# A change to a kernel

A Trainium2 kernel in raw Bass. Each change is traced through the code before it is run; then its result is given, and at the end why.

## The inputs

From the reference program:

~~~python
D_MODEL = 2048
BATCH = 1
SEQ = 256
DEPTH = 1
DEC_BATCH = 8
DEC_SEQ = 1
PAST_LEN = 2048
PAGE_SIZE = 128
D_CONV = D_MODEL // 2
CONV_W = 3
N_HEADS = 8
DK = D_MODEL // 32
DV = 2 * DK
QK_W = N_HEADS * 2 * DK
V_W = N_HEADS * DV
ROT_DIM = DK // 4
ROPE_THETA = 500000.0
N_MEM = 256
MEM_HEADS = 4
MEM_HD = D_MODEL // 8
CROSS_W = MEM_HEADS * MEM_HD
N_BRANCH = 3
N_KEYS = 128
N_EXPERTS = N_KEYS * N_KEYS
PEER_HEADS = 8
PEER_TOPK = 16
D_KEY = 256
Q_BLOCK = 128
PEER_BLOCK = 128
EPS = 1e-6
NEG_INF = -1e30
IN_WIDTHS = (D_CONV, D_CONV, D_CONV, QK_W, QK_W, V_W, CROSS_W, N_BRANCH * D_MODEL)
IN_COLS = sum(IN_WIDTHS)
SPLIT_POINTS = tuple(int(s) for s in np.cumsum(IN_WIDTHS)[:-1])
kernel_name = "hybrid_conv_diffattn_mem_peer_step"
~~~

The reference program's inputs, by name, type and shape:

~~~text
x_prompt: float32 [1, 256, 2048]
x_sample: float32 [8, 1, 2048]
mem_prompt: float32 [1, 256, 2048]
cache_k: float32 [1, 160, 128, 8, 128]
cache_v: float32 [1, 160, 128, 8, 128]
page_table: int32 [8, 16]
state_conv: float32 [1, 8, 2, 1024]
cache_mem_k: float32 [1, 8, 256, 4, 256]
cache_mem_v: float32 [1, 8, 256, 4, 256]
norm1_w: float32 [1, 2048]
w_in: float32 [1, 2048, 13312]
conv_w: float32 [1, 3, 1024]
q_norm_w: float32 [1, 64]
k_norm_w: float32 [1, 64]
lambda_q1: float32 [1, 64]
lambda_k1: float32 [1, 64]
lambda_q2: float32 [1, 64]
lambda_k2: float32 [1, 64]
subln_w: float32 [1, 128]
mem_norm_w: float32 [1, 2048]
w_mem_kv: float32 [1, 2048, 2048]
mq_norm_w: float32 [1, 256]
mk_norm_w: float32 [1, 256]
w_conv_out: float32 [1, 1024, 2048]
w_diff_out: float32 [1, 1024, 2048]
w_cross_out: float32 [1, 1024, 2048]
w_o: float32 [1, 2048, 2048]
norm2_w: float32 [1, 2048]
w_peer_q: float32 [1, 2048, 2048]
sub_keys: float32 [1, 2, 128, 128]
peer_u: float32 [1, 16384, 2048]
peer_v: float32 [1, 16384, 2048]
~~~

## The kernel

This version passes the check below. Parts that the changes do not touch are left out, as marked.

~~~python
from contextlib import ExitStack, contextmanager
import numpy as np
import concourse.bass as bass
from concourse import mybir
F32 = mybir.dt.float32
I32 = mybir.dt.int32
U32 = mybir.dt.uint32
ALU = mybir.AluOpType
ACT = mybir.ActivationFunctionType
X = mybir.AxisListType.X
ds = bass.ds
P = 128
D = 2048
KC = D // P
TP, TS = 256, 8
NT = TP + TS
DC = D // 2
BC = DC // P
HEADS, DK, DV = 8, 64, 128
MH, MD, NM = 4, 256, 256
PAGES, PAGE = 16, 128
POOL_PAGES = 160
NKEY, PH, TOPK = 128, 8, 16
# ... lines 24 to 26 left out
BLK = 256
NR = 2
TILES = [(0, P), (P, P), (TP, TS)]
class Steps:
    def __init__(self, eng, sem):
        self.eng, self.sem, self.base, self.k = eng, sem, 0, 0
    def run(self, ins):
        ins.then_inc(self.sem, 1)
        self.k += 1
    def settle(self):
        self.eng.wait_ge(self.sem, self.base + self.k)
# ... lines 38 to 50 left out
def build(nc, A, O):
# ... lines 52 to 56 left out
    w_br = [A[n][0].rearrange("(k p) n -> p k n", p=P) for n in ("w_conv_out", "w_cross_out", "w_diff_out")]
    gate_col = [7 * 1024, 7 * 1024 + 2 * D, 7 * 1024 + D]
    cache_k = A["cache_k"][0].rearrange("n t h d -> (n t) (h d)")
    cache_v = A["cache_v"][0].rearrange("n t h d -> (n t) (h d)")
    cmem_k = A["cache_mem_k"][0].rearrange("b m h d -> (b m) (h d)")
# ... lines 62 to 67 stand in the diff
        def sb(name, shape, dt=F32):
            return ctx.enter_context(nc.sbuf_tensor("sb_" + name, shape, dt))
        def sem(name):
            return ctx.enter_context(nc.semaphore(name))
        ps = ctx.enter_context(nc.psum_tensor("ps", [P, 8, 512], F32))
        wring = sb("wring", [P, NR, KC, BLK])
        bregion = sb("bregion", [P, 4096])
        ring4 = sb("ring4", [P, 4, DC])
        hT = sb("hT", [P, KC, NT])
        conv = sb("conv", [P, 3 * BC, NT])
        rows = sb("rows", [P, 3, 4 * DC])
        mkv = sb("mkv", [P, 2, 2 * DC])
        S = sb("S", [P, TS, PAGES, 2 * HEADS])
        Ad = sb("Ad", [P, TS, PAGES, HEADS])
        oreg = sb("oreg", [P, 2 * BC, NT])
        memT = bregion[:, :].rearrange("p (k m) -> p k m", k=KC)
        bwring = bregion[:, :].rearrange("p (s k n) -> p s k n", s=NR, k=BC)
        merged = conv[:, BC:3 * BC, :]
# ... lines 86 to 91 left out
        x_rows, h2_rows = rows[:, :, 0:D], rows[:, :, D:2 * D]
# ... lines 93 to 100 left out
        colrows, lam4 = work[0:72, 0:P], work[:, P:P + 4 * DK].rearrange("p (a n) -> p a n", a=4)
# ... lines 102 to 127 left out
        hflat = hT[:, :, :].rearrange("p k n -> p (k n)")
# ... lines 129 to 145 left out
        ident = sb("ident", [P, P])
        ones = sb("ones", [P, P])
        cols = sb("cols", [P, 72])
        stT = sb("stT", [P, BC, 2 * TS])
# ... lines 150 to 153 left out
        zst = sb("zst", [P, 2, NT])
        stat = sb("stat", [P, 64])
        pt = sb("pt", [1, TS * PAGES], I32)
        Sm = sb("Sm", [P, TS, 2, MH])
        small = sb("small", [P, 5, P])
        head_rows, halves, half_rows = stat[:, 48:48 + HEADS], stat[:, 56:58], stat[:, 32:40]
# ... lines 160 to 172 stand in the diff
            n2_in lam_pre lam_exp o_taken own_values_done
            sums_masked sums_added columns_done columns_kept sub_taken gather_turn loop_turn""".split()
        s = {n: sem(n) for n in names}
        pq_landed = {n: sem(f"pq_landed{n}") for n in (0, 3)}
        w_landed = [sem(f"w_landed{i}") for i in range(NR)]
# ... lines 178 to 183 left out
        G_QKV, G_CONV, G_MEM, G_GATE, G_O, G_PQ = 0, 16, 28, 36, 60, 68
        C_QKV, C_CONV, C_MEM, C_O, C_PQ = 0, 32, 56, 72, 88
        R_QKV, R_O, R_PQ = 0, 32, 48
# ... lines 187 to 205 left out
        def v_slot(g, j):
            if g == 2 * PH - 1:
                return g * TOPK + TS + j // 2
            return g * TOPK + j + (TS if g >= PH else 0)
        def own_v_slot(b):
# ... lines 211 to 216 stand in the diff
        ATTN = MH + HEADS
        AREA = ps[:, 3:6, :].rearrange("p a b -> p (a b)")
        block = ctx.enter_context(nc.Block())
        @block.sync
        def _(sp):
            sp.dma_start(x_rows[:, 0, :], A["x_prompt"][0, 0:P, :]).then_inc(s["x_in"], 16)
            sp.dma_start(x_rows[:, 1, :], A["x_prompt"][0, P:2 * P, :]).then_inc(s["x_in1"], 16)
            sp.dma_start(x_rows[0:TS, 2, :], A["x_sample"].rearrange("b t d -> (b t) d")).then_inc(s["x_in2"], 16)
            sp.dma_start(colrows[0:16, :], A["norm1_w"][0].rearrange("(k p) -> k p", p=P)).then_inc(s["cols_in"], 16)
            sp.dma_start(colrows[16:32, :], A["mem_norm_w"][0].rearrange("(k p) -> k p", p=P)).then_inc(s["cols_in"], 16)
            sp.dma_start(colrows[32:56, :], A["conv_w"][0].rearrange("w (k p) -> (w k) p", p=P)).then_inc(s["cols_in"], 16)
            sp.dma_start(colrows[56:72, :], A["norm2_w"][0].rearrange("(k p) -> k p", p=P)).then_inc(s["cols_in"], 16)
            def fetch(r, src, col):
                sp.dma_start(wring[:, r], src[:, :, ds(col, BLK)]).then_inc(w_landed[r], 16)
            def stream(n, src, col, c0, before):
                for r in range(NR):
                    if before:
                        sp.wait_ge(s[before[0]], before[1] - 2 * (NR - 1 - r))
                    fetch(r, src, col + r * BLK)
                with sp.Fori(0, n // NR - 1) as i:
                    for r in range(NR):
                        sp.wait_ge(s["chunk_full"], i * (2 * NR) + (c0 + 2 * r + 2))
# ... lines 239 to 242 left out
            def gate_weights(b, n, r, i=0):
                sp.wait_ge(s["y_full"], i * (2 * NR) + (16 * b + 2 * n - 2))
                fetch(r, w_in, i * (NR * BLK) + (gate_col[b] + n * BLK))
            def branch_weights(b, n, r, i=0):
                sp.dma_start(bwring[:, r], w_br[b][:, :, ds(i * (NR * BLK) + n * BLK, BLK)]).then_inc(bw_landed[r], 16)
            for b in range(3):
                if b == 0:
                    sp.wait_ge(s["chunk_full"], C_O - 2)
                    fetch(0, w_in, gate_col[b])
                    sp.wait_ge(s["chunk_full"], C_O)
# ... lines 253 to 259 left out
                with sp.Fori(0, 8 // NR - 1) as i:
# ... lines 261 to 263 left out
            def late_query_weights(n):
                for t in range(2):
                    sp.dma_start(pq_late[:, t], w_pq[:, t * BC:(t + 1) * BC, n * BLK:(n + 1) * BLK]).then_inc(s["late_rows_in"], 16)
            for n in range(8):
                if n < NR:
# ... lines 269 to 274 stand in the diff
                if n == 3:
                    sp.dma_start(pq_oreg, w_pq[:, :, 3 * BLK:4 * BLK]).then_inc(pq_landed[3], 16)
                if n == 4:
                    sp.wait_ge(s["qk_stored"], 64)
                    late_query_weights(4)
            for n in (1, 2):
                sp.wait_ge(s["chunk_full"], C_O + 12 + 2 * n)
                fetch(n - 1, w_pq, n * BLK)
            for n in (5, 6):
                sp.wait_ge(s["chunk_full"], C_PQ + parts_through(n - 4))
                fetch(n - 5, w_pq, n * BLK)
            sp.wait_ge(s["chunk_full"], C_PQ + parts_through(4))
            late_query_weights(7)
            sp.wait_ge(s["chunk_full"], C_PQ + parts_through(7))
            sp.dma_start(h2_rows[:, 1, :], A["norm2_w"][0:1, :].to_broadcast([P, D])).then_inc(s["late_rows_in"], 16)
            sp.dma_start(h2_rows[0:TS, 2, :], A["norm2_w"][0:1, :].to_broadcast([TS, D])).then_inc(s["late_rows_in"], 16)
            sp.wait_ge(s["y_ready"], 1)
            sp.dma_start(O["y_prompt"][0, 0:P, :], x_rows[:, 0, :]).then_inc(s["y_stored"], 16)
            sp.wait_ge(s["y_ready"], 2)
            sp.dma_start(O["y_sample"].rearrange("b t d -> (b t) d"), x_rows[0:TS, 2, :]).then_inc(s["y_stored"], 16)
            for q in range(4):
                sp.wait_ge(s["y_part"], q + 1)
                sp.dma_start(O["y_prompt"][0, P:2 * P, q * 512:(q + 1) * 512], x_rows[:, 1, q * 512:(q + 1) * 512]).then_inc(s["y_stored"], 16)
            sp.wait_ge(s["y_stored"], 96)
        @block.gpsimd
        def _(pool):
# ... lines 301 to 309 left out
            pool.sem_inc(s["consts"], 1)
            pool.wait_ge(s["x_in"], 16)
            pool.wait_ge(s["x_in1"], 16)
            pool.dma_start(pt[:, :], A["page_table"].rearrange("(a b) n -> a (b n)", a=1)).then_inc(s["pt_in"], 16)
            st_rows = ring4[0:2 * TS, 0, :]
            pool.dma_start(st_rows, A["state_conv"][0].rearrange("b t c -> (b t) c")).then_inc(s["st_in"], 16)
            for dst, name in ((qn_w, "q_norm_w"), (kn_w, "k_norm_w"), (mq_w, "mq_norm_w"), (mk_w, "mk_norm_w")):
                pool.dma_start(dst[:, :], A[name][0:1, :].to_broadcast([P, dst.shape[1]])).then_inc(s["small_in"], 16)
            pool.dma_start(sub_w[:, :], A["subln_w"].rearrange("a p -> p a")).then_inc(s["small_in"], 16)
            for j, name in enumerate(("lambda_q1", "lambda_k1", "lambda_q2", "lambda_k2")):
# ... lines 320 to 331 stand in the diff
                    b = i * 2 + g // 4
                    pool.wait_ge(s["token_done"], i * 2 + (g // 4 + 1))
                    pool.dma_start(qb[:, par, :], q_dram[ds(b, 1), :].to_broadcast([P, DC])).then_inc(qb_landed[par], 16)
                for r in range(4):
                    n = i * 32 + (g * 4 + r)
                    pool.wait_ge(s["kpage_used"], n + 1)
                    page = pool.value_load(pt[0:1, ds(n, 1)], min_val=0, max_val=POOL_PAGES - 1)
                    pool.dma_start(kpages[4 * half + r], cache_k[ds(page * PAGE, PAGE), :]).then_inc(k_landed[4 * half + r], 16)
            def multiply_pages(i, g):
                par, half = g // 4, g % 2
                pool.wait_ge(qb_landed[par], i * 16 + 16)
                for r in (1, 3):
                    pool.wait_ge(k_landed[4 * half + r], i * 64 + 16 * (g // 2 + 1))
                    st(nc.gpsimd.tensor_tensor(kpages[4 * half + r], kpages[4 * half + r], qb[:, par, :], ALU.mult))
                    pool.sem_inc(s["kprod_ready"], 1)
# ... lines 347 to 356 left out
            pool.dma_start(mq_dram, rows[0:TS, 2, 3 * DC:4 * DC]).then_inc(s["q_scratch"], 16)
            pool.wait_ge(s["q_scratch"], 32)
            with pool.Fori(0, TS // 2) as i:
                for par in range(2):
                    b = i * 2 + par
                    pool.wait_ge(s["token_done"], i * 2 + (TS + par + 1))
                    pool.dma_start(qb[:, par, :], mq_dram[ds(b, 1), :].to_broadcast([P, DC])).then_inc(qb_landed[par], 16)
                    for t in range(2):
                        pool.wait_ge(s["kpage_used"], i * 4 + (TS * PAGES + 4 + 2 * par + t + 1))
                        pool.dma_start(ring4[:, 2 * par + t, :], cmem_k[ds(b * NM + t * P, P), :]).then_inc(k_landed[2 * par + t], 16)
            for c, (po, so) in ((1, ("k_prompt", "k_sample")), (2, ("v_prompt", "v_sample"))):
                pool.dma_start(O[po][0, 0].rearrange("(t p) h d -> p t (h d)", p=P),
                               rows[:, 0:2, c * DC:(c + 1) * DC]).then_inc(s["qk_stored"], 16)
# ... lines 370 to 407 left out
            pool.sem_inc(s["consts"], 1)
# ... lines 409 to 419 left out
            pool.sem_inc(s["consts"], 1)
# ... lines 421 to 438 left out
            def gather_v_rows(first, last):
                for v in range(first, last):
                    if v in (0, 2, 4, 6):
                        pool.wait_ge(s["chunk_full"], C_PQ + parts_through((3, 5, 6, 7)[v // 2]))
# ... lines 443 to 472 left out
                gather(peer_v, u_slots[(U_SLOTS + j // 2) % UR], picks(2 * PH - 1, j + 1), u_landed[(U_SLOTS + j // 2) % UR])
            pool.wait_ge(s["qk_stored"], 64)
        @block.tensor
        def _(pe):
# ... lines 477 to 526 stand in the diff
            def turner(c0, m0):
                def turn(q, m):
                    pe.wait_ge(s["chunk_taken"], m + (c0 + 4 + 1))
                    pe.wait_ge(s["rows_taken"], m + (m0 + 1))
                    for t, (first, n) in enumerate(TILES):
# ... lines 532 to 546 stand in the diff
                pe.wait_ge(s["rows_taken"], 32 + 2)
                for j in range(BC):
                    last = nc.tensor.transpose(ps[0:2 + TS, 6 + j // 4, (j % 4) * P:(j % 4 + 1) * P], conv[:, BC + j, TP - 2:NT], ident[:, :])
                last.then_inc(s["cs_full"], 1)
            def own_scores():
                pe.wait_ge(s["self_in"], 1)
                mm(ps[:, 3, 0:P], ones[0:TS, :], small[0:TS, 0, :], start=True, stop=True).then_inc(s["self_full"], 1)
            def turn_maxima(m, n):
                pe.wait_ge(s["max_full"], m + 1)
                nc.tensor.transpose(ps[0:n, 6, 0:P], small[:, 1, 0:n], ident[:, :]).then_inc(s["max_diag"], 1)
            def spread_maxima(m, n):
                pe.wait_ge(s["mb_full"], m + 1)
                mm(ps[:, 6, P:P + n], ones[0:n, :], small[0:n, 2, 0:n], start=True, stop=True).then_inc(s["max_diag"], 1)
            def sum_partitions(m, n):
                pe.wait_ge(s["sum_in"], m + 1)
                mm(ps[:, 7, P:P + n], ones[:, :], small[:, 1, 0:n], start=True, stop=True).then_inc(s["sum_full"], 1)
            with pe.Fori(0, 8 // NR) as i:
                for r in range(NR):
                    pe.wait_ge(w_landed[r], i * 16 + 16 * (G_MEM // NR + 1))
                    for t in range(2):
                        pe.wait_ge(s["chunk_taken"], i * (2 * NR) + (C_MEM + 2 * r + t + 1))
                        for k in range(KC):
                            last = mm(ps[:, 2 * r + t, 0:BLK], memT[:, k, t * P:(t + 1) * P], wring[:, r, k, :], start=(k == 0), stop=(k == KC - 1))
                        last.then_inc(s["chunk_full"], 1)
            conv_state()
            pe.wait_ge(s["chunk_taken"], C_O + 4)
            own_scores()
            def gate_chunk(b, r, c, q, operand, landed, between=None, ready=None, bank=2):
                pe.wait_ge(s["gate_done"], q + 1)
                for k in range(KC):
                    last = mm(ps[:, c, 0:NT], wring[:, r, k, c * P:(c + 1) * P], hT[:, k, :], start=(k == 0), stop=(k == KC - 1))
                    if k == KC - 1:
                        last.then_inc(s["gate_full"], 1)
                    if between:
                        between(q, k)
                pe.wait_ge(s["y_taken"], q + 2 if bank == 2 else 2)
# ... lines 583 to 593 left out
            def turn_in(a):
# ... lines 595 to 603 left out
                for o, (src, col) in enumerate(srcs):
                    for f in range(halves_of):
                        for t in range(2):
                            at = (o * halves_of + f) * 256 + t * P
# ... lines 608 to 645 left out
            def value_round(n):
# ... lines 647 to 655 left out
                for q in range(2):
                    for p in pages:
                        g = p % 4
                        if p < MEM_PAGES:
                            w, first, final = Sm[:, p // 2, p % 2, :], True, True
                        else:
                            d = p - MEM_PAGES
                            w, first, final = Ad[:, d // PAGES, d % PAGES, :], n % 4 == 0, n % 4 == 3
# ... lines 664 to 679 left out
            def aside(q, k):
                if (q, k) == (1, 23):
                    turn_maxima(0, nk)
                if (q, k) == (2, 11):
                    spread_maxima(0, nk)
                if (q, k) == (3, 8):
                    sum_partitions(0, nk)
                if (q, k) == (4, 4):
                    turn_maxima(1, nm)
                if (q, k) == (4, 17):
                    spread_maxima(1, nm)
                if (q, k) == (5, 17):
                    sum_partitions(1, nm)
                if (q, k) == (6, 4):
                    own_values(q)
                a = (q - 2) // 2
                if 0 <= a < ATTN:
                    if (q % 2, k) == (0, 0):
                        turn_in(a)
                    if (q % 2, k) == (0, 8):
                        scores_of(a)
                    if (q % 2, k) == (1, 6):
                        turn_back(a)
                    if (q % 2, k) == (1, 14):
                        outputs_of(a)
                if 7 <= q < 11 and k == 18:
                    value_round(q - 7)
                if 8 <= q < 12 and k == 10:
                    columns(q, q - 8)
                if 11 <= q < 27 and k in (6, 18):
                    value_round(MEM_ROUNDS + 2 * (q - 11) + k // 18)
                if 13 <= q < 29 and q % 2 and k == 12:
                    columns(q, MEM_ROUNDS + (q - 13) // 2)
                if (q, k) == (28, 12):
                    sub_sums(0)
                if (q, k) == (29, 8):
                    sub_sums(4)
            for q in range(32):
                b, g, r, c = q // 16, q // 2, q // 2 % NR, q % 2
                if c == 0:
                    pe.wait_ge(w_landed[r], 16 * ((G_GATE + g) // NR + 1))
# ... lines 721 to 729 left out
            def branch(b, g0, n, operand, ready):
                with pe.Fori(0, n // NR) as i:
                    for r in range(NR):
                        g = g0 // NR + b * (8 // NR)
                        pe.wait_ge(w_landed[r], i * 16 + 16 * (G_GATE // NR + g + 1))
                        for c in range(2):
                            gate_chunk(b, r, c, i * (2 * NR) + (16 * b + 2 * g0 + 2 * r + c), operand, i * 16 + 16 * (g + 1), ready=ready)
            branch(2, 0, 8, oT_diff, "sub_scaled")
            pe.wait_ge(s["merge_ready"], 1)
            pe.wait_ge(s["sk_in"], 16)
            for c in range(2):
# ... lines 741 to 762 stand in the diff
                pe.wait_ge(s["rows_taken"], R_PQ + i + 1)
                for t, (first, n) in enumerate(TILES):
                    if lo <= first < hi:
                        last = mm(ps[0:n, 4 + i % 2, t * P:(t + 1) * P], zst[:, i % 2, first:first + n], skT[:, j % 2, :], start=True, stop=True)
                last.then_inc(s["tr_full"], 1)
            for i, (j, lo, hi) in enumerate(PQ_PARTS):
                b, c = j // 2, j % 2
                if i == 0 or j >= 2 and c == 0:
                    if b in (0, 3):
                        pe.wait_ge(pq_landed[b], 16)
                    elif b in (4, 7):
                        pe.wait_ge(s["late_rows_in"], 32 if b == 4 else 64)
                    else:
# ... lines 776 to 781 stand in the diff
                    score(0)
                    score(1)
                if i >= 3:
                    score(i - 1)
            score(len(PQ_PARTS) - 1)
            pe.wait_ge(s["rows_taken"], R_PQ + 2 + len(PQ_PARTS))
            pe.wait_ge(s["chunk_taken"], C_PQ + 4 + len(PQ_PARTS))
            pe.wait_ge(s["zero_ready"], 1)
            def add_zero(t, start, stop):
                n = TILES[t][1]
# ... lines 792 to 814 left out
            for v in range(PH * TOPK):
                if v == TURN:
                    pe.wait_ge(s["sT_in"], 1)
                    nc.tensor.transpose(ps[:, 4, 0:TS], own_idx_f[0:TS, :], ident[0:TS, 0:TS])
                    nc.tensor.transpose(ps[:, 4, TS:2 * TS], gates[0:TS, 2, :], ident[0:TS, 0:TS]).then_inc(s["sT_full"], 1)
# ... lines 820 to 835 left out
        def _(act):
            st = Steps(act, s["act_done"])
            A_ = nc.scalar.activation
            act.sem_inc(s["chunk_taken"], 4)
            act.sem_inc(s["gate_done"], 2)
            junk = cflat[:, 0:D]
            def square_sums(tiles):
                for col, src, n in tiles:
                    st(A_(junk[0:n], src, ACT.Square, accum_out=stat[0:n, col:col + 1]))
            def root(n, ap):
                act.wait_ge(s["sqrt_in"], n)
                st(A_(ap, ap, ACT.Sqrt))
                act.sem_inc(s["sqrt_out"], 1)
            act.wait_ge(s["x_clear"], 1)
            st(A_(stat[:, 60:61], stat[:, 60:61], ACT.Square))
            act.wait_ge(s["x_in"], 16)
# ... lines 852 to 865 stand in the diff
            act.sem_inc(s["x_ss"], 1)
            root(2, stat[:, 3:5])
            act.wait_ge(s["lam_pre"], 1)
            st(A_(lam[:, 0:2], lam[:, 0:2], ACT.Exp))
            act.sem_inc(s["lam_exp"], 1)
            def to_stage(n_chunks, c0, m0):
                with st.loop(n_chunks // 4, 4) as i:
                    for q in range(4):
                        act.wait_ge(s["chunk_full"], i * 4 + (c0 + q + 1))
                        act.wait_ge(s["rows_taken"], i * 4 + (m0 + q + 1))
                        st(A_(zst[:, q % 2, :], ps[:, q, 0:NT], ACT.Copy))
                        act.sem_inc(s["chunk_taken"], 1)
            def to_rows(n_chunks, c0, m0, out, col):
                act.wait_ge(s["rows_taken"], m0 + 2)
                with st.loop(n_chunks // 4, 12) as i:
                    for q in range(4):
                        act.wait_ge(s["chunk_full"], i * 4 + (c0 + q + 1))
                        st(A_(zst[:, q % 2, :], ps[:, q, 0:NT], ACT.Copy))
                        act.sem_inc(s["chunk_taken"], 1)
                        act.wait_ge(s["tr_full"], i * 4 + (m0 + q + 1))
                        at = ds(i * (4 * P) + (col + q * P), P)
                        st.run(A_(out[:, 0:2, at], ps[:, 4 + q % 2, 0:2 * P].rearrange("p (t n) -> p t n", t=2), ACT.Copy))
# ... lines 888 to 900 stand in the diff
                        act.wait_ge(s["chunk_full"], i * 4 + (C_CONV + 4 * i0 + q + 1))
                        st(A_(cflat[:, ds(i * (4 * NT) + (4 * i0 + q) * NT, NT)], ps[:, q, 0:NT], ACT.Copy))
                        act.sem_inc(s["chunk_taken"], 1)
            conv_chunks(0, 6)
# ... lines 905 to 911 stand in the diff
            root(4, small[:, 3, 0:60])
            for n in range(4, 11):
                memory_chunk(n // 4, n % 4)
            root(5, small[:, 3, 0:8])
            for n in range(11, 16):
                memory_chunk(n // 4, n % 4)
            def sigmoid(q):
                act.wait_ge(s["gate_full"], q + 1)
                act.wait_ge(s["y_taken"], q + 1)
                st(A_(zst[:, q % 2, :], ps[:, q % 2, 0:NT], ACT.Sigmoid))
                act.sem_inc(s["gate_done"], 1)
# ... lines 923 to 927 left out
            def exponentials(a):
                u = a % 2
                act.wait_ge(s["sm_ready"], a + 1)
                for n in range(2 if a < MH else 4):
                    if a < MH:
                        dst, src, scale = temp[:, 1024 + n * 256:1024 + (n + 1) * 256], AREA[:, 1024 + n * 256:1024 + (n + 1) * 256], MD ** -0.5
                    else:
                        dst, scale = temp[:, 512 + n * 256:512 + (n + 1) * 256], DK ** -0.5
# ... lines 936 to 962 left out
            for q in range(32):
# ... lines 964 to 978 left out
                if q == 29:
                    root(6, sq_mkv[:, 0:BC * NT])
            act.sem_inc(s["attn_done"], 1)
            def gates_of(first, n):
                with st.loop(n // 4, 4) as i:
                    for q in range(4):
                        act.wait_ge(s["gate_full"], i * 4 + (first + q + 1))
                        act.wait_ge(s["y_taken"], i * 4 + (first + q + 1))
# ... lines 987 to 1003 stand in the diff
            def stage_part(i):
                j, lo, hi = PQ_PARTS[i]
                act.wait_ge(s["chunk_full"], C_PQ + i + 1)
                st(A_(zst[:, i % 2, lo:hi], ps[:, i % 4, lo:hi], ACT.Copy))
                act.sem_inc(s["chunk_taken"], 1)
            def keep_scores(i):
                j, lo, hi = PQ_PARTS[i]
                act.wait_ge(s["tr_full"], R_PQ + i + 1)
                for t, (first, n) in enumerate(TILES):
                    if lo <= first < hi:
                        st.run(A_(scores[0:n, t, j * P:(j + 1) * P], ps[0:n, 4 + i % 2, t * P:(t + 1) * P], ACT.Copy))
                st.settle()
                act.sem_inc(s["rows_taken"], 1)
# ... lines 1017 to 1027 left out
            def winners(g):
                t, at = g // PH, slice(g % PH * TOPK, (g % PH + 1) * TOPK)
# ... lines 1030 to 1071 left out
        def _(dve):
            st = Steps(dve, s["dve_done"])
            V = nc.vector
            TT, TSC, STT, CP, RED, REC = V.tensor_tensor, V.tensor_scalar, V.scalar_tensor_tensor, V.tensor_copy, V.tensor_reduce, V.reciprocal
            def signal(name, n=1):
                dve.sem_inc(s[name], n)
            def root(n):
                signal("sqrt_in")
                dve.wait_ge(s["sqrt_out"], n)
# ... lines 1081 to 1085 left out
            for t in (1, 2):
                dve.wait_ge(s[("x_in1", "x_in2")[t - 1]], 16)
                n = TILES[t][1]
                st.run(V.tensor_tensor_reduce(out=squares[0:n] if t == 1 else cflat[0:n, 2 * D:3 * D], in0=x_rows[0:n, t, :], in1=x_rows[0:n, t, :], scale=1.0, scalar=0.0,
                                              op0=ALU.mult, op1=ALU.add, accum_out=stat[0:n, t:t + 1]))
            st.settle()
            def row_factors(n, ap):
                dve.wait_ge(s["x_ss"], n)
                st(TSC(ap, ap, 1.0 / D, EPS, ALU.mult, ALU.add))
# ... lines 1095 to 1115 stand in the diff
            st(RED(lam[:, 0:1], lam4[:, 0, :], X, ALU.add))
# ... lines 1117 to 1126 stand in the diff
            dve.wait_ge(s["xT_full"], KC)
            st(V.memset(rows[:, 2, :], 0.0))
            def rows_from(n_chunks, m0, out):
                with st.loop(n_chunks // 4, 8) as i:
                    for q in range(4):
                        dve.wait_ge(s["tr_full"], i * 4 + (m0 + q + 1))
                        at = ds(i * (4 * P) + q * P, P)
                        st.run(CP(out[:, 0:2, at], ps[:, 4 + q % 2, 0:2 * P].rearrange("p (t n) -> p t n", t=2)))
                        st(CP(out[0:TS, 2, at], ps[0:TS, 4 + q % 2, 2 * P:3 * P]))
                        signal("rows_taken")
            rows_from(8, R_QKV, rows)
            dve.wait_ge(s["small_in"], 80)
            dve.wait_ge(s["rope_in"], 16)
            r_ = small[:, 3, :]
            def row_norms(groups, area, n_root):
                sq3 = area[:, 0:3 * DC].rearrange("p (t n) -> p t n", t=3)
                at = 0
# ... lines 1144 to 1331 left out
            def maxima_of(a):
                u = a % 2
                dve.wait_ge(s["s_full"], a + 1)
                if a < MH:
                    n, scale = 2, MD ** -0.5
                    st(RED(stat[:, 16 * u:16 * u + n], AREA[:, 1024:1536].rearrange("p (a n) -> p a n", a=2), X, ALU.max))
                else:
                    n, scale = 4, DK ** -0.5
# ... lines 1340 to 1470 left out
            with st.loop(4, 8) as i:
                for q in range(4):
                    dve.wait_ge(s["gate_done"], i * 4 + (32 + q + 3))
                    dve.wait_ge(s["y_full"], i * 4 + (32 + q + 1))
                    at = ds(i * (4 * NT) + (BC + q) * NT, NT)
# ... lines 1476 to 1478 left out
            signal("merge_ready")
            dve.wait_ge(s["sk_full"], 1)
            st(CP(skT, ps[:, 6, 0:2 * P].rearrange("p (c d) -> p c d", c=2)))
            signal("sk_ready")
            dve.wait_ge(s["x_again"], 32)
            st.run(V.memset(zero512, 0.0))
            st.run(V.memset(wz, 0.0))
            dve.wait_ge(s["consts"], 3)
            st.run(CP(iota_f, iota_i))
# ... lines 1488 to 1494 stand in the diff
                own = ps[0:TS, 4 + m % 2, 2 * P:3 * P]
                st.run(TT(rows[:, 0:2, at], src, rows[:, 0:2, at], ALU.add))
                st(TT(rows[0:TS, 2, at], own, rows[0:TS, 2, at], ALU.add))
                signal("rows_taken")
                for t, (_, n) in enumerate(TILES):
                    part = x_rows[0:n, t, at]
                    st.run(V.tensor_tensor_reduce(out=cflat[0:n, t * P:(t + 1) * P], in0=part, in1=part, scale=1.0, scalar=0.0,
                                                  op0=ALU.mult, op1=ALU.add, accum_out=block_sums[0:n, t, m:m + 1]))
                st.settle()
# ... lines 1504 to 1512 left out
            def late_norms():
                dve.wait_ge(s["late_rows_in"], 96)
# ... lines 1515 to 1531 left out
            def route(t, h):
# ... lines 1533 to 1546 left out
                at = slice(h * TOPK, (h + 1) * TOPK)
# ... lines 1548 to 1561 left out
            def route_next(g):
# ... lines 1563 to 1565 left out
                at = slice(h * TOPK, (h + 1) * TOPK)
# ... lines 1567 to 1582 left out
            def weigh(g):
                t, at = g // PH, slice(g % PH * TOPK, (g % PH + 1) * TOPK)
# ... lines 1585 to 1682 left out
~~~

## The check

Each version is built for the chip and then run in the instruction-level simulator with its race detector on. The run must end, and the outputs must be finite and agree with the reference within bounds. A version can fail by a data race, a semaphore race, a deadlock, NaN or inf, wrong values, a read of memory that it has not written, or a refusal by the build. The simulator fills memory that was never written with NaN and refuses most reads of bytes that still belong to an earlier tile.

## Change 1, to the kernel above

~~~diff
--- before.py
+++ after.py
@@ -62,6 +62,7 @@
     cmem_v = A["cache_mem_v"][0].rearrange("b m h d -> (b m) (h d)")
     peer_u, peer_v = A["peer_u"][0], A["peer_v"][0]
     q_dram = nc.dram_tensor("q_rows_scratch", [TS, DC], F32, kind="Internal").ap()
+    xT_dram = nc.dram_tensor("x_columns_scratch", [P, KC * NT], F32, kind="Internal").ap()
     mq_dram = nc.dram_tensor("mq_rows_scratch", [TS, DC], F32, kind="Internal").ap()
     ctx = ExitStack()
     with ctx:
@@ -160,13 +161,13 @@
         own_sum = mq_w[:, :]
         mask = small[:, 0:4, :].rearrange("p a b -> p (a b)").rearrange("p (t n) -> p t n", t=2)
         Sm_f = Sm[:, :, :, :].rearrange("p a b c -> p (a b c)")
-        names = """consts x_in x_in1 x_in2 x_ss2 x_clear xT_taken2 mem_in cols_in st_in small_in lam_in rope_in pt_in x_ss x_scaled xT_full xT_taken
-            cols_full cols_ready st_full chunk_full chunk_taken tr_full rows_taken kprod_ready
+        names = """consts x_in x_in1 x_in2 x_factors x_clear xT_scaled mem_in cols_in st_in small_in lam_in rope_in pt_in x_ss xT_kept xT_back xT_full xT_taken
+            cols_full st_full st_taken chunk_full chunk_taken tr_full rows_taken kprod_ready
             scores_clear q_ready qk_stored q_scratch kpage_used token_done conv_ready cs_full cs_rows
             conv_stored sqrt_in sqrt_out mk_ready mkv_stored self_full self_in max_full max_diag mb_full
             exp_in exp_out sum_in sum_full a_ready tt_full qk_T s_full sm_ready exp_ready
             p_ready at_full at_ready o_full attn_done vpage_used vo_ready sub_in sub_full sub_scaled
-            gate_full gate_done y_full y_taken merge_ready x_again late_rows_in h2T_full h2T_taken
+            gate_full gate_done y_full y_taken merge_ready x_again late_rows_in x1T_full h2T_taken
             sk_in sk_full sk_ready gate_in gate_out idx_ready sT_full sT_in u_used a_in a_out w_ready
             own_idx_ready own_gate_in own_gate_out own_a_in own_a_out own_w_ready spread_full spread_used y_part
             diag_ready v_used yo_full y_ready y_stored zero_ready dve_done act_done pool_done
@@ -211,6 +212,10 @@
             return PH * TOPK + b
         def v_before(n):
             return max(0, (n - V_LEAD + 1) * (V_SLOTS - V_LEFT) // (U_SLOTS - V_LEAD))
+        def x_bank(k):
+            return k % 7 if k < 14 else k - 10
+        xT = oreg
+        spread_factors = ps[:, 7, 72:72 + NT]
         selfA = small[:, 4, 64:128].rearrange("p (h b) -> p h b", h=HEADS)
         def first_unit(a):
             return 2 * a + 2
@@ -269,6 +274,9 @@
                     sp.wait_ge(s["y_full"], 46 + 2 * n)
                 else:
                     sp.wait_ge(s["chunk_full"], C_O + 2 * (n - NR) + 2)
+                if n == 1:
+                    sp.wait_ge(s["xT_kept"], 16)
+                    sp.dma_start(hflat, xT_dram).then_inc(s["xT_back"], 16)
                 fetch(n % NR, w_o, n * BLK)
                 if n == 2:
                     sp.dma_start(pq_early, w_pq[:, :, 0:BLK]).then_inc(pq_landed[0], 16)
@@ -320,12 +328,15 @@
                 pool.dma_start(lam4[:, j, :], A[name][0:1, :].to_broadcast([P, DK])).then_inc(s["lam_in"], 16)
             pool.dma_start(h2_rows[:, 0:2, :], A["mem_prompt"][0].rearrange("(t p) d -> p t d", p=P)).then_inc(s["mem_in"], 16)
             pool.dma_start(rope[:, :, :], rope_tab).then_inc(s["rope_in"], 16)
+            pool.wait_ge(s["xT_taken"], KC)
+            pool.dma_start(xT_dram, xT[:, :, :].rearrange("p a b -> p (a b)")).then_inc(s["xT_kept"], 16)
             pool.wait_ge(s["q_ready"], 1)
             pool.dma_start(q_dram, rows[0:TS, 2, 0:DC]).then_inc(s["q_scratch"], 16)
             pool.wait_ge(s["q_scratch"], 16)
             pool.wait_ge(s["pt_in"], 16)
             pool.wait_ge(s["st_full"], 1)
             pool.wait_ge(s["small_in"], 80)
+            pool.wait_ge(s["xT_kept"], 16)
             def load_pages(i, g):
                 par, half = g // 4 % 2, g % 2
                 if g % 4 == 0:
@@ -477,50 +488,80 @@
             mm = nc.tensor.matmul
             def warm(n):
                 for _ in range(n):
-                    mm(ps[:, 5, :], ident[:, :], ones[:, :].unsqueeze(1).broadcast_to([P, 4, P]), start=True, stop=True)
+                    mm(ps[:, 7, :], ident[:, :], ones[:, :].unsqueeze(1).broadcast_to([P, 4, P]), start=True, stop=True)
             pe.wait_ge(s["consts"], 1)
-            warm(9)
-            pe.wait_ge(s["cols_in"], 64)
-            nc.tensor.transpose(ps[:, 7, 0:72], colrows, ident[0:72, 0:72]).then_inc(s["cols_full"], 1)
-            warm(4)
+            warm(3)
             def transpose_rows(src, k, bank, tiles):
                 for t, (first, n) in enumerate(tiles):
                     last = nc.tensor.transpose(ps[:, bank, first:first + n], src[0:n, t, k * P:(k + 1) * P], ident[0:n, 0:n])
                 return last
-            pe.wait_ge(s["x_scaled"], 2)
-            for k in range(KC):
+            def turn_x(t, k):
+                first, n = TILES[t]
+                return nc.tensor.transpose(ps[:, x_bank(k), first:first + n], x_rows[0:n, t, k * P:(k + 1) * P], ident[0:n, 0:n])
+            pe.wait_ge(s["x_in"], 16)
+            for k in range(7):
+                turn_x(0, k)
+            pe.wait_ge(s["x_in1"], 16)
+            for k in range(7):
+                turn_x(1, k)
+            pe.wait_ge(s["x_in2"], 16)
+            for k in range(7):
+                turn_x(2, k).then_inc(s["xT_full"], 1)
+            for k in range(7, KC):
+                pe.wait_ge(s["xT_taken"], k - 6 if k < 14 else k - 2)
+                turn_x(0, k)
+                turn_x(1, k)
+                turn_x(2, k).then_inc(s["xT_full"], 1)
                 if k == 7:
-                    pe.wait_ge(s["cols_ready"], 1)
-                if k >= 8:
-                    pe.wait_ge(s[("xT_taken", "xT_taken2")[k % 2]], (k - 8) // 2 + 1)
-                transpose_rows(x_rows, k, k % 8, TILES[0:2])
-                mm(ps[:, k % 8, TP:NT], x_rows[0:TS, 2, k * P:(k + 1) * P], small[0:TS, 2, 0:TS], start=True, stop=True).then_inc(s["xT_full"], 1)
-            pe.wait_ge(s["xT_taken"], BC)
-            pe.wait_ge(s["xT_taken2"], BC)
-            pe.wait_ge(s["st_in"], 16)
-            for j in range(BC):
-                last = nc.tensor.transpose(ps[:, 6, j * 16:(j + 1) * 16], ring4[0:16, 0, j * P:(j + 1) * P], ident[0:16, 0:16])
-            last.then_inc(s["st_full"], 1)
-            def chunk(r, c, n, rhs):
+                    pe.wait_ge(s["cols_in"], 64)
+                    nc.tensor.transpose(ps[:, 7, 0:72], colrows, ident[0:72, 0:72]).then_inc(s["cols_full"], 1)
+                if k == 9:
+                    pe.wait_ge(s["x_factors"], 1)
+                    for t, (first, n) in enumerate(TILES):
+                        last = mm(spread_factors[:, first:first + n], ones[0:n, :], small[0:n, t, 0:n], start=True, stop=True)
+                    last.then_inc(s["cols_full"], 1)
+            def turn_state():
+                pe.wait_ge(s["st_in"], 16)
+                for j in range(BC):
+                    last = nc.tensor.transpose(ps[:, 6, j * 16:(j + 1) * 16], ring4[0:16, 0, j * P:(j + 1) * P], ident[0:16, 0:16])
+                last.then_inc(s["st_full"], 1)
+            def turn_memory(k):
+                if k == 0:
+                    pe.wait_ge(s["mem_in"], 16)
+                    pe.wait_ge(s["st_taken"], 1)
+                if k >= 2:
+                    pe.wait_ge(s["xT_taken"], KC + k - 1)
+                transpose_rows(h2_rows, k, 6 + k % 2, TILES[0:2]).then_inc(s["xT_full"], 1)
+            def chunk(r, c, n, rhs, fresh=False):
                 pe.wait_ge(s["chunk_taken"], n + 1)
+                if fresh:
+                    pe.wait_ge(s["xT_taken"], 11)
                 for k in range(KC):
+                    if fresh:
+                        pe.wait_ge(s["xT_scaled"], k + 1)
                     last = mm(ps[:, (2 * r + c) % 4, 0:NT], wring[:, r, k, c * P:(c + 1) * P], rhs[:, k, :], start=(k == 0), stop=(k == KC - 1))
                 last.then_inc(s["chunk_full"], 1)
-            def linear(g0, n_blocks, c0, rhs, turn=None, pending=None):
+            def linear(g0, n_blocks, c0, rhs, turn=None, pending=None, fresh=False, aside=None):
                 def four(i, pair, n0, first):
                     for r in range(NR):
                         pe.wait_ge(w_landed[r], i * 16 + 16 * pair)
                         for c in range(2):
                             q = 2 * r + c
-                            chunk(r, c, i * (2 * NR) + (n0 + q), rhs)
+                            chunk(r, c, i * (2 * NR) + (n0 + q), rhs, fresh and first and q == 0)
+                            if aside:
+                                aside(n0 - c0 + q)
                             if first and q == 0:
                                 if pending:
                                     pending()
                             elif turn:
                                 turn((q - 1) % 4, i * (2 * NR) + (n0 - c0 + q - 1))
                 four(0, g0 // NR + 1, c0, True)
-                with pe.Fori(0, n_blocks // NR - 1) as i:
-                    four(i, g0 // NR + 2, c0 + 2 * NR, False)
+                if aside:
+                    for n in range(1, n_blocks // NR):
+                        four(0, g0 // NR + 1 + n, c0 + 2 * NR * n, False)
+                else:
+                    with pe.Fori(0, n_blocks // NR - 1) as i:
+                        four(i, g0 // NR + 2, c0 + 2 * NR, False)
                 def last_turn():
                     turn(2 * NR - 1, 2 * n_blocks - 1)
                 return last_turn
@@ -532,15 +573,15 @@
                         last = nc.tensor.transpose(ps[0:n, 4 + q % 2, t * P:(t + 1) * P], zst[:, q % 2, first:first + n], ident[:, :])
                     last.then_inc(s["tr_full"], 1)
                 return turn
-            linear(G_QKV, 4, C_QKV, hT, turner(C_QKV, R_QKV))()
-            pe.wait_ge(s["x_scaled"], 3)
-            pe.wait_ge(s["rows_taken"], 2 + 8)
-            for k in range(KC):
-                if k >= 4:
-                    pe.wait_ge(s["xT_taken"], BC + k - 3)
-                transpose_rows(h2_rows, k, 4 + k % 4, TILES[0:2]).then_inc(s["xT_full"], 1)
-            pe.wait_ge(s["xT_taken"], BC + KC)
-            last_rows = linear(G_QKV + 4, 12, C_QKV + 8, hT, turner(C_QKV + 8, R_QKV + 8))
+            def after_query(n):
+                if n == 1:
+                    turn_state()
+            def after_key(n):
+                turn_memory(2 * n)
+                turn_memory(2 * n + 1)
+            linear(G_QKV, 4, C_QKV, hT, turner(C_QKV, R_QKV), fresh=True, aside=after_query)()
+            last_rows = linear(G_QKV + 4, 4, C_QKV + 8, hT, turner(C_QKV + 8, R_QKV + 8), aside=after_key)
+            last_rows = linear(G_QKV + 8, 8, C_QKV + 16, hT, turner(C_QKV + 16, R_QKV + 16), pending=last_rows)
             linear(G_CONV, 12, C_CONV, hT, pending=last_rows)
             def conv_state():
                 pe.wait_ge(s["conv_ready"], 1)
@@ -741,22 +782,13 @@
                 last = nc.tensor.transpose(ps[:, 6, c * P:(c + 1) * P], sk_rows[:, c, :], ident[:, :])
             last.then_inc(s["sk_full"], 1)
             o_turn = turner(C_O, R_O)
-            for j in range(KC + 2):
-                if j < KC:
-                    if j % 2 == 0:
-                        pe.wait_ge(w_landed[j // 2 % NR], 16 * (G_O // NR + j // 4 + 1))
-                    chunk(j // 2 % NR, j % 2, C_O + j, merged)
-                if 1 <= j <= KC:
+            for j in range(KC):
+                if j % 2 == 0:
+                    pe.wait_ge(w_landed[j // 2 % NR], 16 * (G_O // NR + j // 4 + 1))
+                chunk(j // 2 % NR, j % 2, C_O + j, merged)
+                if j >= 1:
                     o_turn((j - 1) % 4, j - 1)
-                if j >= 2:
-                    k = j - 2
-                    if k == 0:
-                        pe.wait_ge(s["sk_ready"], 1)
-                    pe.wait_ge(s["rows_taken"], R_O + 2 + k + 1)
-                    if k >= 2:
-                        pe.wait_ge(s["h2T_taken"], k - 1)
-                    transpose_rows(x_rows, k, 6 + k % 2, TILES).then_inc(s["h2T_full"], 1)
-            pe.wait_ge(s["h2T_taken"], KC)
+            pe.wait_ge(s["sk_ready"], 1)
             def score(i):
                 j, lo, hi = PQ_PARTS[i]
                 pe.wait_ge(s["chunk_taken"], C_PQ + 4 + i + 1)
@@ -776,6 +808,10 @@
                         pe.wait_ge(w_landed[(b - 1) % 4], 16 * (G_PQ // NR + b // 4 + 1))
                 pe.wait_ge(s["chunk_taken"], C_PQ + i + 1)
                 for k in range(KC):
+                    if i == 0:
+                        pe.wait_ge(s["h2T_taken"], k + 1)
+                    if i == 0 and k == 4:
+                        o_turn((KC - 1) % 4, KC - 1)
                     last = mm(ps[:, i % 4, lo:hi], pq_block(b, k)[:, c * P:(c + 1) * P], hT[:, k, lo:hi], start=(k == 0), stop=(k == KC - 1))
                 last.then_inc(s["chunk_full"], 1)
                 if i == 1:
@@ -852,14 +888,11 @@
             square_sums([(0, x_rows[:, 0, :], P)])
             act.sem_inc(s["x_ss"], 1)
             st(A_(stat[:, 61:62], stat[:, 61:62], ACT.Sqrt))
-            root(1, stat[:, 0:3])
-            act.wait_ge(s["x_ss2"], 1)
-            st(A_(x_rows[:, 1, :], x_rows[:, 1, :], ACT.Copy, scale=stat[:, 1:2]))
-            act.sem_inc(s["x_scaled"], 1)
-            act.wait_ge(s["cols_ready"], 1)
-            for k in range(0, KC, 2):
+            for k in range(KC):
+                if k == 2:
+                    root(1, stat[:, 0:3])
                 act.wait_ge(s["xT_full"], k + 1)
-                st(A_(hT[:, k, :], ps[:, k % 8, 0:NT], ACT.Copy, scale=cols[:, k:k + 1]))
+                st(A_(xT[:, k, :], ps[:, x_bank(k), 0:NT], ACT.Copy))
                 act.sem_inc(s["xT_taken"], 1)
             act.wait_ge(s["mem_in"], 16)
             square_sums([(3 + t, h2_rows[:, t, :], P) for t in range(2)])
@@ -888,13 +921,23 @@
                         st(A_(out[0:TS, 2, at], ps[0:TS, 4 + q % 2, 2 * P:3 * P], ACT.Copy))
                         act.sem_inc(s["rows_taken"], 1)
             to_stage(8, C_QKV, R_QKV)
-            for k in range(KC, 2 * KC):
-                if k == KC + 8:
+            act.wait_ge(s["rows_taken"], R_QKV + 8 + 2)
+            for n in range(8):
+                act.wait_ge(s["chunk_full"], C_QKV + 8 + n + 1)
+                st(A_(zst[:, n % 2, :], ps[:, n % 4, 0:NT], ACT.Copy))
+                act.sem_inc(s["chunk_taken"], 1)
+                if n == 0:
                     root(3, small[:, 3, 0:48])
-                act.wait_ge(s["xT_full"], k + 1)
-                st(A_(memT[:, k - KC, :], ps[:, 4 + k % 4, 0:NM], ACT.Copy, scale=cols[:, k:k + 1]))
-                act.sem_inc(s["xT_taken"], 1)
-            to_rows(24, C_QKV + 8, R_QKV + 8, rows, DC)
+                for k in (2 * n, 2 * n + 1):
+                    act.wait_ge(s["xT_full"], KC + k + 1)
+                    st(A_(memT[:, k, :], ps[:, 6 + k % 2, 0:NM], ACT.Copy, scale=cols[:, KC + k:KC + k + 1]))
+                    act.sem_inc(s["xT_taken"], 1)
+                act.wait_ge(s["tr_full"], R_QKV + 8 + n + 1)
+                at = slice(DC + n * P, DC + (n + 1) * P)
+                st.run(A_(rows[:, 0:2, at], ps[:, 4 + n % 2, 0:2 * P].rearrange("p (t n) -> p t n", t=2), ACT.Copy))
+                st(A_(rows[0:TS, 2, at], ps[0:TS, 4 + n % 2, 2 * P:3 * P], ACT.Copy))
+                act.sem_inc(s["rows_taken"], 1)
+            to_rows(16, C_QKV + 16, R_QKV + 16, rows, 2 * DC)
             def conv_chunks(i0, n):
                 with st.loop(n, 4) as i:
                     for q in range(4):
@@ -905,7 +948,7 @@
             act.wait_ge(s["token_done"], 2 + TS)
             def memory_chunk(i, q):
                 act.wait_ge(s["chunk_full"], i * 4 + (C_MEM + q + 1))
-                st(A_(mkv[:, q % 2, ds(i * (2 * BLK) + (q // 2) * BLK, BLK)], ps[:, q % 4, 0:BLK], ACT.Copy))
+                st(A_(mkv[:, q % 2, ds(i * (2 * BLK) + (q // 2) * BLK, BLK)], ps[:, q % 4, 0:BLK], ACT.Copy, scale=stat[:, 3 + q % 2:4 + q % 2]))
                 act.sem_inc(s["chunk_taken"], 1)
             for q in range(4):
                 memory_chunk(0, q)
@@ -987,17 +1030,13 @@
                         st(A_(zst[:, q % 2, :], ps[:, q % 2, 0:NT], ACT.Sigmoid))
                         act.sem_inc(s["gate_done"], 1)
             gates_of(32, 16)
-            for j in range(KC + 2):
-                if j < KC:
-                    act.wait_ge(s["chunk_full"], C_O + j + 1)
-                    act.wait_ge(s["rows_taken"], R_O + j + 1)
-                    st(A_(zst[:, j % 2, :], ps[:, j % 4, 0:NT], ACT.Copy))
-                    act.sem_inc(s["chunk_taken"], 1)
-                if j < 2:
-                    continue
-                k = j - 2
-                act.wait_ge(s["h2T_full"], k + 1)
-                st(A_(hT[:, k, :], ps[:, 6 + k % 2, 0:NT], ACT.Copy, scale=cols[:, 56 + k:57 + k]))
+            for j in range(KC):
+                act.wait_ge(s["chunk_full"], C_O + j + 1)
+                act.wait_ge(s["rows_taken"], R_O + j + 1)
+                st(A_(zst[:, j % 2, :], ps[:, j % 4, 0:NT], ACT.Copy))
+                act.sem_inc(s["chunk_taken"], 1)
+                act.wait_ge(s["x1T_full"], j + 1)
+                st(A_(hT[:, j, :], hT[:, j, :], ACT.Copy, scale=cols[:, 56 + j:57 + j]))
                 act.sem_inc(s["h2T_taken"], 1)
             root(7, stat[:, 0:3])
             act.wait_ge(s["scores_clear"], 1)
@@ -1095,21 +1134,17 @@
                 root(n)
                 st(REC(ap, ap))
             row_factors(1, stat[:, 0:3])
-            signal("x_ss2")
             dve.wait_ge(s["consts"], 1)
-            st.run(TSC(x_rows[:, 0, :], x_rows[:, 0, :], stat[:, 0:1], None, ALU.mult))
-            st.run(TSC(small[0:TS, 2, 0:TS], ident[0:TS, 0:TS], stat[0:TS, 2:3], None, ALU.mult))
+            for t, (_, n) in enumerate(TILES):
+                st.run(TSC(small[0:n, t, 0:n], ident[0:n, 0:n], stat[0:n, t:t + 1], None, ALU.mult))
             st.settle()
-            signal("x_scaled")
-            dve.wait_ge(s["cols_full"], 1)
+            signal("x_factors")
+            dve.wait_ge(s["cols_full"], 2)
             st(CP(cols[:, :], ps[:, 7, 0:72]))
-            signal("cols_ready")
-            for k in range(1, KC, 2):
-                dve.wait_ge(s["xT_full"], k + 1)
-                st(TSC(hT[:, k, :], ps[:, k % 8, 0:NT], cols[:, k:k + 1], None, ALU.mult))
-                signal("xT_taken2")
-            dve.wait_ge(s["st_full"], 1)
-            st(CP(stT[:, :, :], ps[:, 6, 0:P].rearrange("p (a b) -> p a b", a=BC)))
+            for k in range(KC):
+                dve.wait_ge(s["xT_taken"], k + 1)
+                st(STT(hT[:, k, :], xT[:, k, :], cols[:, k:k + 1], spread_factors, ALU.mult, ALU.mult))
+                signal("xT_scaled")
             dve.wait_ge(s["lam_in"], 64)
             st(TT(lam4[:, 0, :], lam4[:, 0, :], lam4[:, 1, :], ALU.mult))
             st(TT(lam4[:, 2, :], lam4[:, 2, :], lam4[:, 3, :], ALU.mult))
@@ -1117,10 +1152,9 @@
             st(RED(lam[:, 1:2], lam4[:, 2, :], X, ALU.add))
             signal("lam_pre")
             row_factors(2, stat[:, 3:5])
-            for t in range(2):
-                st.run(TSC(h2_rows[:, t, :], h2_rows[:, t, :], stat[:, 3 + t:4 + t], None, ALU.mult))
-            st.settle()
-            signal("x_scaled")
+            dve.wait_ge(s["st_full"], 1)
+            st(CP(stT[:, :, :], ps[:, 6, 0:P].rearrange("p (a b) -> p a b", a=BC)))
+            signal("st_taken")
             dve.wait_ge(s["lam_exp"], 1)
             st(TT(lam[:, 2:3], lam[:, 1:2], lam[:, 0:1], ALU.subtract))
             st(TSC(lam[:, 3:4], lam[:, 2:3], LAM_INIT, None, ALU.subtract))
@@ -1488,7 +1522,15 @@
             block_sums = small[:, 0, 0:3 * KC].rearrange("p (t m) -> p t m", t=3)
             st(V.memset(block_sums, 1.0))
             signal("zero_ready")
+            dve.wait_ge(s["xT_back"], 16)
+            def add_columns(j):
+                dve.wait_ge(s["chunk_taken"], C_O + 4 + j + 1)
+                st(TT(hT[:, j, :], zst[:, j % 2, :], hT[:, j, :], ALU.add))
+                signal("x1T_full")
+            add_columns(0)
             for m in range(KC):
+                if m + 1 < KC:
+                    add_columns(m + 1)
                 dve.wait_ge(s["tr_full"], R_O + m + 1)
                 at = slice(m * P, (m + 1) * P)
                 src = ps[:, 4 + m % 2, 0:2 * P].rearrange("p (t n) -> p t n", t=2)
~~~

### Trace

1. The hunks, in diff order.
 - DRAM scratch `xT_dram` [128, 4224].
 - Names: `x_factors`, `xT_scaled`, `xT_kept`, `xT_back`, `st_taken`, `x1T_full` come; `x_ss2`, `xT_taken2`, `x_scaled`, `cols_ready`, `h2T_full` go (net +1).
 - Helpers `x_bank`, `xT = oreg`, `spread_factors` (bank 7, columns 72 to 335).
 - SP: reload of `hflat` at output block n == 1.
 - Pool: store of `xT`, and a wait on `xT_kept` before the page loads.
 - PE start: raw x turned through banks 0 to 6, factors spread in bank 7, state and memory turns moved beside QKV chunks, `linear` gains `fresh` and `aside`.
 - PE output phase: x1 transposes removed; last turn moved inside PQ part 0.
 - ACT: raw copies to `xT`, key chunks interleaved with `memT`, `memory_chunk` scaled by `stat[:, 3:5]`, in-place scale of `hT`.
 - DVE: diagonals in `small`, scaling into `hT`, `st_taken`, `add_columns`.

2. PSUM reuse at the start. k = 0..6 use banks 0..6. k = 7 waits `xT_taken` 1 (bank 0 copied); k = 13 waits 7 (bank 6). k = 14 uses bank 4, last held by k = 11, and waits 12. k = 15 uses bank 5, held by k = 12, and waits 13. All exact. Chunk 0 writes bank 0 after `xT_taken` 11, which covers k = 7..10 in banks 0..3. It also waits `xT_scaled` 16 by its last k, so later turns into banks 4, 5 and 6 follow every copy.

3. Does bank 7 lose `cols` or the factors? `warm` writes it first. `colrows` goes to columns 0..71 at k = 7, the factors to 72..335 at k = 9. By the Trainium skill's PSUM page, `first_mm` clears bits and not data, so the first 72 columns keep their values. DVE waits `cols_full` 2 before it touches the bank, so PE and DVE do not meet there. The next PE write is `turn_memory(1)`, after chunk 0 has waited for all sixteen `xT_scaled`. Closed.

4. Are the factors right and legal? Row t is `ident * stat[0:n, t]`. `ones[0:n, :]` as lhsT has K = n and M = 128, so every partition of column j receives factor j. The STT has one PSUM input and one SBUF tensor input, with `cols` as pointer scalar. The PSUM page permits one PSUM tensor input. The value is x * weight * factor, as before.

5. Start-up cycle? PE at k = 9 needs `xT_taken` 3, and ACT does `root(1)` before copy 2. That root needs `sqrt_in` 1 from DVE, which needs `x_ss` 1 (posted before ACT's loop) and the x loads. PE has already published k = 0 and 1 without factors. DVE then posts `x_factors`. No cycle.

6. Use of `oreg`. ACT writes `xT[:, k]` and settles; DVE reads it after `xT_taken` k+1; Pool stores it after 16. If `kpages` lie in `oreg`, their load follows `xT_kept` 16 and also `st_full`. `turn_state` is issued after chunk 0, which waited `xT_scaled` 16, so DVE's reads are also finished. The aliases `squares`, `work` and the norm area are left out; no printed line places them in `oreg`.

7. `linear` with `aside`. Query: n_blocks 4, one extra `four` with pair g0//2 + 2 and n0 = c0 + 4, equal to the Fori at i = 0. Turns: q = 0 gives m = 3, then 4, 5, 6, and `last_turn` gives 7. Key uses chunks 8..15, V and the memory queries chunks 16..31 with 8 blocks; 4 + 4 + 8 = 16 blocks. Correct.

8. Key phase interleaving. PE after chunk 8 runs `turn_memory(0)` and `(1)`, having waited `mem_in` and `st_taken`. ACT at n = 0 copies the chunk, passes `root(3)`, takes two memory turns, then waits `tr_full` 9. PE reaches that turn after chunk 9 and `turn_memory(2)`, `(3)`, which wait `xT_taken` 17 and 18; ACT has posted both. Middle trip n = 4: memory 8 and 9 need 23 and 24, posted at ACT n = 3. Last trip n = 7: turn 7 is pending behind V chunk 16, which needs `chunk_taken` 17; with the initial 4 this is chunk 12 taken, already true. No deadlock. `root(3)` depends on DVE query work, whose turns PE finished before chunk 8.

9. Does `st_taken` close a loop? DVE waits `st_full` after `row_factors(2)`. PE posts it after chunk 1 with the initial credits; `root(2)` needs only memory squares and DVE. The `rows_from` trips follow. Closed.

10. Rows. Memory rows sit at columns 2048..4095 of tiles 0 and 1. Key rows go to 1024..2047; V begins at 2048 only after ACT waited `xT_full` 32. `cols[:, 16 + k]` is read by ACT through DVE to `xT_scaled` to PE to `xT_full`, which orders it. Memory output partition is the token and q % 2 is its tile, so the late scale `stat[:, 3 + q % 2]` gives the same product. Does something overwrite `stat[:, 3:5]` first? `maxima_of(0)` is MH with n = 2 and waits `s_full` 1, so it runs in the gate phase, after the MEM chunks; n = 4 starts at a = 4, later still. The DVE decode lines between are left out; the named views start at 32.

11. Reload of `hT`. SP at n = 1 has waited `y_full` 48. The last gate matmuls precede the last branch product on PE, and MATMULs complete in order, so no PE reader remains. `xT_kept` 16 orders the DRAM write before this read. DVE waits `xT_back` 16. Both sides are [128, 4224].

12. Output loop. `add_columns(j)` waits `chunk_taken` C_O + 4 + j + 1: ACT has staged chunk j. ACT reuses `zst[j % 2]` after `rows_taken` R_O + j + 1, two of which are initial, so row j-2 is done. DVE performs `add_columns(j-1)` before finishing row j-2, so reader j-2 has ended. For j = 0, only the row-free column add is needed. For j = 2, DVE adds column 1 before row 0, and row 0 needs turn 0, issued after chunk 1. ACT's wait on `x1T_full` 2 needs nothing beyond staged chunk 1. For j = 15, DVE adds column 15 at m = 14, which then needs turn 14, issued in the loop.

13. The moved turn. PE in PQ part 0 waits `h2T_taken` 1..5, then runs `o_turn(3, 15)` into bank 5, while the open group is in bank 0. Column 15 needs row 13, whose turn is already issued, so `h2T_taken` 16 never waits for turn 15. Does `stage_part(0)` or `(1)` overwrite live `zst`? Its `chunk_full` follows turn 15 on PE and the wait for all sixteen `h2T_taken`, hence after `add_columns(15)`. `score(0)` in bank 4 waits rows through 14; `score(1)` in bank 5 waits row 15. `sk_ready` is waited before either.

14. Values: `hT` = raw x columns plus the projection, times norm2, as the old transpose of updated rows gave. The row factor still comes later from `block_sums`.

15. Weighing. No fault appears on the printed lines. The riskiest new access is `hT` overwritten by the reload, closed by `sp.wait_ge(s["y_full"], 46 + 2 * n)` at n = 1; next is `oreg` as an early buffer, closed for the pages by `xT_kept` and `st_full`. The remaining doubt is hidden aliases of `oreg` and hidden uses of `stat[:, 3:5]`. The forecast is a pass.

Verdict before the run: it passes the check (chance of passing: 77 in 100).

### Result

The version passed the check. It also gave the right result on a Trainium2 chip.

## Why change 1 passed

A near version failed with a data race:

~~~text
PsumBankConflict: PSUM bank conflict (core 0): DVE READ(ps) and the earlier PE WRITE(ps) both use PSUM bank 7, partitions 0-31, and nothing orders them: the earlier instruction is PE instruction #36 and engine DVE is only synchronized with PE instructions through #28.
Prior Instruction I-6923 :  PE Matmult out=[dt.float32@ps_set+3784:[[4096, 128], [1, 128]]] in=[dt.float32@sb_small_set+128:[[640, 128], [1, 128]], dt.float32@sb_ones_set:[[128, 128], [1, 128]]] start_tensor_calc=True stop_tensor_calc=True tile_size=(128, 128) tile_position=(0, 0) 
[cut]
~~~

From that version to this one:

~~~diff
--- before.py
+++ after.py
@@ -1140,7 +1140,6 @@
             st.settle()
             signal("x_factors")
-            dve.wait_ge(s["cols_full"], 1)
+            dve.wait_ge(s["cols_full"], 2)
             st(CP(cols[:, :], ps[:, 7, 0:72]))
-            dve.wait_ge(s["cols_full"], 2)
             for k in range(KC):
                 dve.wait_ge(s["xT_taken"], k + 1)
~~~

The place most easily broken is PSUM bank 7. It receives the `colrows` transpose at k = 7 and the three factor matmuls at k = 9, and each group ends in one increment of `cols_full`. DVE's first read of the bank is `st(CP(cols[:, :], ps[:, 7, 0:72]))`. In this version `dve.wait_ge(s["cols_full"], 2)` stands before it, so all bank 7 writes of this phase are complete.

The near version waited for 1 before that copy and for 2 after it. Its message names a PE write at `ps_set+3784`. Bank 7 starts at 3584, so this is column 200 = 72 + 128, the t = 1 factor matmul. Counting PE matmuls and transposes gives 3 + 21 + 3 + 1 = 28 for the `colrows` transpose, then 6 turns and two factor matmuls, 36. DVE was synchronized only through #28. The cut message does not print the DVE instruction, but the `cols` copy is the only DVE read of bank 7 between the wait for 1, which reaches #28, and the wait for 2. Its columns 0 to 71 do not overlap columns 200 to 327.

The deciding rule, from the message and the Trainium skill's PSUM page, is that two engines must be ordered by bank and quadrant, not by address. The next PE write there, `turn_memory(1)`, follows chunk 0's wait for `xT_scaled` 16. The near version on a chip: not run.

The trace in hindsight. Step 3 decided it: it named both bank 7 groups, the wait for 2 before DVE touches the bank, and the later guard through `xT_scaled`. Steps 6 and 10 leaned on left-out lines: the aliases of `oreg`, and hidden uses of `stat[:, 3:5]`. The simulator pass settles that no alias broke this version there, and the chip run gave the right result as well.

To carry over. When a change puts two PE results in one PSUM bank and quadrant, check that the other engine's first read waits for the last PE write there, even if its own columns were finished earlier, unless that later PE write itself waits for the read.
